# A change to a kernel

A Trainium2 kernel in raw Bass for eight cores. Each change is traced through the code before it is run; then its result is given, and at the end why.

## The inputs

From the reference program:

~~~python
D_MODEL = 2048
BATCH = 8
SEQ = 2048
DEPTH = 4
CHUNK = 64
QBLK = 128
EPS = 1e-6
A_HEADS = 8
A_NOPE = 128
A_ROPE = 64
A_VDIM = 128
A_QLORA = 512
A_KVLORA = 256
ROPE_THETA = 10000.0
B_HEADS = 8
B_HDIM = 128
B_PREV = 8
B_BAND = (B_PREV + 1) * CHUNK
REL_CLIP = 128
SG_WIDTH = D_MODEL
SG_GROUPS = 8
SG_LEN = 128
A_WIDTH = A_HEADS * A_VDIM
B_WIDTH = B_HEADS * B_HDIM
AB_WIDTH = A_WIDTH + B_WIDTH
AB_IN = A_QLORA + A_KVLORA + A_ROPE + 3 * B_WIDTH + AB_WIDTH
N_EVEN = (DEPTH + 1) // 2
N_ODD = DEPTH // 2
kernel_name = "hybrid_mla_bandattn_gmlp_sandwich_adaln"
def setup_inputs(seed: int = 0) -> dict:
    key = jax.random.key(seed)
    ks = jax.random.split(key, 20)
    f32 = jnp.float32
    nrm = lambda k, shp, s: jax.random.normal(k, shp, f32) * s
    return {
        "x": nrm(ks[0], (BATCH, SEQ, D_MODEL), 1.0),
        "c": nrm(ks[1], (BATCH, D_MODEL), 1.0),
        "w_mod": nrm(ks[2], (DEPTH, D_MODEL, 3 * D_MODEL), 0.5 * D_MODEL ** -0.5),
        "b_mod": nrm(ks[3], (DEPTH, 3 * D_MODEL), 0.01),
        "g_pre": 1.0 + nrm(ks[4], (DEPTH, D_MODEL), 0.05),
        "g_post": 1.0 + nrm(ks[5], (DEPTH, D_MODEL), 0.05),
        "ab_w_in": nrm(ks[6], (N_EVEN, D_MODEL, AB_IN), D_MODEL ** -0.5),
        "a_g_q": 1.0 + nrm(ks[7], (N_EVEN, A_QLORA), 0.05),
        "a_w_uq": nrm(ks[8], (N_EVEN, A_QLORA, A_HEADS * (A_NOPE + A_ROPE)), A_QLORA ** -0.5),
        "a_g_kv": 1.0 + nrm(ks[9], (N_EVEN, A_KVLORA), 0.05),
        "a_w_ukv": nrm(ks[10], (N_EVEN, A_KVLORA, A_HEADS * (A_NOPE + A_VDIM)), A_KVLORA ** -0.5),
        "b_rel_bias": nrm(ks[11], (N_EVEN, B_HEADS, 2 * REL_CLIP + 1), 0.5),
        "ab_w_out": nrm(ks[12], (N_EVEN, AB_WIDTH, D_MODEL), AB_WIDTH ** -0.5),
        "sg_w_in": nrm(ks[13], (N_ODD, D_MODEL, 3 * SG_WIDTH), D_MODEL ** -0.5),
        "sg_ln_g": 1.0 + nrm(ks[14], (N_ODD, SG_WIDTH), 0.05),
        "sg_ln_b": nrm(ks[15], (N_ODD, SG_WIDTH), 0.01),
        "sg_w_s": nrm(ks[16], (N_ODD, SG_GROUPS, SG_LEN, SG_LEN), 0.5 * SG_LEN ** -0.5),
        "sg_b_s": 1.0 + nrm(ks[17], (N_ODD, SG_GROUPS, SG_LEN), 0.05),
        "sg_w_out": nrm(ks[18], (N_ODD, SG_WIDTH, D_MODEL), SG_WIDTH ** -0.5),
    }
~~~

## The kernel

This version passes the check below. Parts that the changes do not touch are left out, as marked.

~~~python
import numpy as np
from contextlib import ExitStack
import concourse.bass as bass
import concourse.mybir as mybir
from concourse.bass_utils import run_bass_kernel_spmd
F32 = mybir.dt.float32
BF16 = mybir.dt.bfloat16
AF = mybir.ActivationFunctionType
ALU = mybir.AluOpType
S = 2048
D = 2048
DEPTH = 4
EPS = 1e-6
# ... lines 14 to 24 stand in the diff
        self.w = {}
        self.r = {}
        self.pr = {}
        self.ow = (None, 0)
        self.closed = False
# ... lines 30 to 33 left out
class Prog:
    NS = 16
    def __init__(self, nc, es):
        self.nc = nc
        self.sem = {e: es.enter_context(nc.semaphore("s_" + e)) for e in CE}
# ... lines 39 to 54 left out
    def _publish(self, r, w, wp, key, val):
# ... lines 56 to 64 left out
        for t in wp:
            if t.closed:
# ... lines 67 to 69 left out
                t.closed = False
            else:
                if t.w.get(key, 0) < val:
                    t.w[key] = val
# ... lines 74 to 79 stand in the diff
            if xs:
                mine = [t for t in (*w, *wp) if t.psum]
                r = [t for t in r if not t.psum]
                wp = [t for t in wp if not t.psum]
                w = [t for t in w if not t.psum] + xs
                for t in xs:
                    for d_ in (t.w, t.r, t.pr):
                        for k, v in d_.items():
                            if k != eng and waits.get(k, 0) < v:
                                waits[k] = v
                own = waits.get(eng)
# ... lines 91 to 104 left out
        for t in wp:
            _merge(waits, t.r)
            if not t.closed:
                _merge(waits, t.pr)
        if eng == "pe":
            waits.pop("pe", None)
        elif xs:
# ... lines 112 to 123 left out
            else:
                waits.pop(eng, None)
        if dma:
# ... lines 127 to 130 left out
            if self.dval[q][slot] > 0:
                waits[key] = max(waits.get(key, 0), self.dval[q][slot])
            self.dval[q][slot] += 16
            self._publish(r, w, wp, key, self.dval[q][slot])
            inc = (self.dsem[q][slot], 16)
# ... lines 136 to 157 left out
        self.stream[eng].append((waits, fn, inc))
    def emit(self, eng, e):
        seen = {}
        for waits, fn, inc in self.stream[eng]:
            for k, v in waits.items():
# ... lines 163 to 170 left out
def build(depth=DEPTH):
    Tok.ALL = []
    nc = bass.Bass("TRN2", target_bir_lowering=False)
    def din(name, shape, dt=F32):
        return nc.dram_tensor(name, list(shape), dt, kind="ExternalInput").ap()
# ... lines 176 to 180 left out
    b_mod = din("b_mod", [4, 6144])
    g_pre = din("g_pre", [4, D])
    g_post = din("g_post", [4, D])
# ... lines 184 to 200 left out
    XS = [dscr("XA", [S, D], F32), dscr("XB", [S, D], F32)]
    MODROW = dscr("MODROW", [4, 3, D], F32)
    VR = dscr("VR", [S, D], F32)
    es = ExitStack()
# ... lines 205 to 218 stand in the diff
        ccol_t = sb("ccol_t", [128, 16], F32)
        P = Prog(nc, es)
# ... lines 221 to 227 stand in the diff
        st2_t = [Tok("st2_%d" % i) for i in range(16)]
        X_t = {id(XS[0]): [Tok("XA%d" % i) for i in range(16)], id(XS[1]): [Tok("XB%d" % i) for i in range(16)],
               id(out): [Tok("out%d" % i) for i in range(16)], id(x_in): [Tok("xin%d" % i) for i in range(16)]}
        MR_t = [[Tok("MR%d_%d" % (l, k)) for k in range(3)] for l in range(4)]
        VR_t = [Tok("VR%d" % i) for i in range(16)]
        def gt(r, ks, ts_):
# ... lines 234 to 244 stand in the diff
            return Wb(a, n).bitcast(F32)
        def WT(a, n):
            return Wt[a:a + n]
        def bank(b):
            return PS[:, b * 512:(b + 1) * 512]
        def mm(o, lhsT, rhs, start, stop, r, w, sig, skip=False):
            if skip:
                P.op("pe", lambda e: e.matmul(o, lhsT, rhs, start=start, stop=stop, skip_group_check=True), r=r, w=w, sig=sig)
            else:
                P.op("pe", lambda e: e.matmul(o, lhsT, rhs, start=start, stop=stop), r=r, w=w, sig=sig)
        def act(o, i, func, r, w=(), wp=(), bias=None, scale=None, accum=None):
            kw = {}
            if bias is not None:
                kw["bias"] = bias
            if scale is not None:
                kw["scale"] = scale
            if accum is not None:
                kw["accum_out"] = accum
            P.op("act", lambda e: e.activation(out=o, in_=i, func=func, **kw), r=r, w=w, wp=wp)
# ... lines 264 to 268 left out
        def stt(eng, o, i0, sc, i1, op0, op1, r, w=(), wp=()):
            P.op(eng, lambda e: e.scalar_tensor_tensor(o, i0, sc, i1, op0, op1), r=r, w=w, wp=wp)
        def tt(eng, o, i0, i1, op, r, w=(), wp=()):
            P.op(eng, lambda e: e.tensor_tensor(o, i0, i1, op), r=r, w=w, wp=wp)
        def cp(eng, o, i, r, w=(), wp=()):
            P.op(eng, lambda e: e.tensor_copy(o, i), r=r, w=w, wp=wp)
        def recip(o, i, r, w=(), wp=()):
            P.op("dve", lambda e: e.reciprocal(o, i), r=r, w=w, wp=wp)
        def mset(eng, o, val, w=(), wp=()):
            P.op(eng, lambda e: e.memset(o, val), w=w, wp=wp)
        def dma(q, o, i, r=(), w=(), wp=()):
            P.op(q, lambda e: e.dma_start(out=o, in_=i), r=r, w=w, wp=wp, dma=True)
        def dmaT(o, i, r=(), w=(), wp=()):
            P.op("sp", lambda e: e.dma_start_transpose(out=o, in_=i), r=r, w=w, wp=wp, dma=True)
# ... lines 283 to 291 left out
        def tile(t):
            return slice(t * 128, (t + 1) * 128)
        def rstd_of(c, s_, n, k=0):
# ... lines 295 to 297 left out
        def wload(view, src, toks):
            dma("pool", view, src.rearrange("(k p) c -> p k c", p=128), w=toks)
        def strip_rows(v):
            return v.rearrange("(j c) -> j c", c=512).unsqueeze(1).to_broadcast([4, 32, 512])
# ... lines 302 to 327 stand in the diff
            dma("sp", ccol_t[:], ccol[:, :], wp=[c_t])
# ... lines 329 to 335 stand in the diff
        def xbuf(t):
            k, a = XB_[(t + 2) % 3]
            return (Rf(a, 8), RT(a, 8)) if k == "R" else (Wf(a, 8), WT(a, 8))
# ... lines 339 to 344 left out
        def h_scale(x, xt, ht, htt):
            c, s_ = newst()
            act(ht, x, AF.Square, r=xt, w=s_ + htt, accum=st[:, c:c + 1])
            rs = rstd_of(c, s_, D)
            stt("dve", x, x, rs, Rf(A_KB, 8), ALU.mult, ALU.mult, r=xt + s_ + RT(A_KB, 8), w=xt)
# ... lines 350 to 356 stand in the diff
            def chain_a(t):
                bs = 4 * (t % 2)
                ps = PS[:, bs * 512:(bs + 4) * 512]
                pt = PS_t[bs:bs + 4]
                x, xt = xbuf(t)
                c, s_ = newst()
# ... lines 363 to 366 left out
                dma("sp", Xnext[tile(t), :], x, r=xt, w=[X_t[id(Xnext)][t]])
# ... lines 368 to 375 left out
            loadx(2)
            if not last:
                load_ab(l + 1)
# ... lines 379 to 388 stand in the diff
                        loadx(t + 3)
                else:
                    if t >= 1:
                        chain_b(t - 1)
                        if t + 2 < 16:
# ... lines 394 to 399 stand in the diff
        def load_lowrank_rest(i):
            wload(Wb(0, 10).rearrange("p (k c) -> p k c", c=320), ab_w_in[i, :, 512:832], WT(0, 10))
            for kc in range(4):
                dma("pool", Wb(12 + kc, 1).rearrange("p (h c) -> p h c", c=64),
                    a_w_uq[i, kc * 128:(kc + 1) * 128, :].rearrange("p (h c) -> p h c", c=192)[:, :, 128:192], w=WT(12 + kc, 1))
        def cq_tile(t, hr, yr, wcq, wcqt, late=None):
# ... lines 406 to 409 left out
            ch, q = 1 + k // 3, k % 3
            sg = G[yr][:, ch, q * 512:(q + 1) * 512]
            sgt = gt(yr, [ch], range(4 * q, 4 * q + 4))
            c, s_ = newst()
# ... lines 414 to 422 left out
        def ckv_pass(hr, yr):
            Y = G[yr]
# ... lines 425 to 454 left out
            def qr(t):
# ... lines 456 to 458 left out
                sv, svt = stage(16, t)
# ... lines 460 to 472 left out
            for t in range(16):
                ckv(t)
                qr(t)
                if t % 4 == 3:
# ... lines 477 to 480 left out
                    sv, svt = stage(8, t)
                    put(sv, svt, 0, Y[:, 8, cols], w=gt(yr, [8], ts4))
                    put(sv, svt, 1, Rb(24, 4)[:, cols], w=RT(24 + t // 4, 1))
                    put(sv, svt, 2, Y[:, 10, cols], w=gt(yr, [10], ts4))
                    put(sv, svt, 3, Y[:, 11, cols], w=gt(yr, [11], ts4))
# ... lines 486 to 492 stand in the diff
            ROPE_C = [3, 5, 7, 9]
            def ldw(n):
                if n < 8:
# ... lines 496 to 503 left out
            def ldv(p):
                wload(Wb(24, 8).rearrange("p (k c) -> p k c", c=256), w_in[:, 2880 + p * 256:2880 + (p + 1) * 256], WT(24, 8))
            def ldtb(m):
                a = 24 + 2 * (m % 2)
# ... lines 508 to 522 stand in the diff
                else:
                    cp("dve", o, bank(b)[:, cols], r=[PS_t[b]], w=w)
            def group(items, done):
                st_ = {}
                fs = []
                def mk(k, f):
# ... lines 529 to 535 stand in the diff
                            fb["busy"] = None
                    return run
                for k, (f, c) in enumerate(items):
                    fs.append((mk(k, f), c))
                return fs
            def proj(nkc, wv, wt, rhs, tg, done):
                def one(kc):
                    def f(b, last):
                        rv, rt = rhs(kc, tg)
                        mm(bank(b), wv[:, kc, :], rv, kc == 0, last, r=wt + rt, w=[PS_t[b]], sig=last)
                    return f
                return group([(one(kc), 1.0) for kc in range(nkc)], done)
# ... lines 548 to 551 left out
            def rhs_ckv(kc, tg):
                if kc == 0:
                    return Y[:, 8, tg * 512:(tg + 1) * 512], gt(yr, [8], range(4 * tg, 4 * tg + 4))
                return Rb(24, 4)[:, tg * 512:(tg + 1) * 512], RT(24 + tg, 1)
            def tgs(tg):
                return slice(tg * 512, (tg + 1) * 512)
# ... lines 558 to 582 stand in the diff
                    wa = 16 + 8 * (n % 2)
                    if which == "q":
                        wv, wt, nkc, rhs = Wb(wa + 4, 1).rearrange("p (k c) -> p k c", c=128), WT(wa + 4, 1), 4, rhs_cq
                    else:
                        wv, wt, nkc, rhs = Wb(wa + 5, 1).rearrange("p (k c) -> p k c", c=256)[:, :, 0:128], WT(wa + 5, 1), 2, rhs_ckv
                else:
                    wa = 4 * (n % 2) + (0 if which == "q" else 8)
                    wv, wt, nkc, rhs = Wb(wa, 4).rearrange("p (k c) -> p k c", c=128), WT(wa, 4), 16, rhs_h
                eng = "dve"
                def done(b):
                    evac(eng, Rb(a, 4)[:, tgs(tg)], b, slice(0, 512), RT(a + tg, 1))
                return proj(nkc, wv, wt, rhs, tg, done)
            def va_fill(n, tg):
                wa = 16 + 8 * (n % 2)
                wv = Wb(wa + 5, 1).rearrange("p (k c) -> p k c", c=256)[:, :, 128:256]
                vv, vt = vbuf(n)
                items = []
                for j in range(4):
                    for kc in range(2):
                        def f(b, last, j=j, kc=kc):
                            t = 4 * tg + j
                            if kc == 0:
                                lv, lt = Y[:, 8, tile(t)], gt(yr, [8], [t])
                            else:
                                lv, lt = Rb(24, 4)[:, tile(t)], RT(24 + tg, 1)
# ... lines 608 to 614 stand in the diff
                items = []
                for j in range(2):
                    for kc in range(16):
                        def f(b, last, j=j, kc=kc):
                            t = 2 * t2 + j
                            mm(bank(b)[:, j * 256:(j + 1) * 256], H[:, kc, tile(t)], wv[:, kc, :], kc == 0, kc == 15,
                               r=gt(hr, [kc], [t]) + WT(24, 8), w=[PS_t[b]], sig=last)
                        items.append((f, 0.55))
# ... lines 623 to 671 stand in the diff
                    a = 8 * (k % 2)
                    return Wb(a, 8), WT(a, 8)
                return RG[yr][:, 12 * 2048:14 * 2048], gt(yr, [12, 13], T16)
            def m_load():
                k = mstate["load"]
                mstate["load"] += 1
                buf, toks = mbuf(k)
                mod_load(*mq[k], buf, toks)
            def m_mm():
                k = mstate["mm"]
                mstate["mm"] += 1
# ... lines 683 to 689 stand in the diff
                    for kt in range(4 * g + 4):
# ... lines 691 to 697 stand in the diff
                        if u < 4:
                            tiles.append((t_, 0, 128 * (u + 1), u))
                        else:
                            tiles.append((t_, 128 * (u - 4), 512, u))
                return tiles
            jobs = []
            for n in range(16):
                for g in range(4):
                    tl = head_tiles(n, g)
                    for idx, tl_ in enumerate(tl):
                        jobs.append((n, g, idx, len(tl), tl_))
            def ptb(k):
                a = 28 + k % 8
# ... lines 711 to 717 stand in the diff
                qa, ka = qbuf(n), kbuf(n)
                q_, k_ = Rb(qa, 4), Rb(ka, 4)
                if n < 8:
                    rc = ROPE_C[n // 2]
                    kc = 10 + n % 2
# ... lines 723 to 727 left out
                else:
# ... lines 729 to 731 left out
                    if kind >= 4:
                        nb_ = min(256, c1 - c0)
                        tt("dve", bank(b)[:, c0:c0 + nb_], bank(b)[:, c0:c0 + nb_], tb[:, 0:nb_], ALU.add, r=RT(a, 2), w=[PS_t[b]])
                    elif kind == 3:
                        tt("dve", bank(b)[:, 0:128], bank(b)[:, 0:128], tb[:, 256:384], ALU.add, r=RT(a, 2), w=[PS_t[b]])
                    act(pt[:, c0:c1], ps, AF.Exp, r=[PS_t[b]], w=ptt, scale=128.0 ** -0.5)
# ... lines 738 to 763 stand in the diff
                if n < 6 and n_a:
                    if min(n_a, (n * 40 + hj) * n_a // 230) > mstate["mm"]:
                        m_mm()
                        if mstate["load"] < n_a:
                            m_load()
                elif len(mq) and 7 <= n <= 10:
                    third = n_head[n] // 3
                    done = mstate["mm"] - n_a - 2 * (n - 7)
                    if mstate["load"] == mstate["mm"] and (done == 0 or done == 1 and hj >= third + 6):
                        m_load()
                    elif mstate["load"] > mstate["mm"] and (done == 0 and hj >= third + 4 or done == 1 and hj >= 2 * third + 6):
                        m_mm()
            ldw(0)
            ldw(1)
# ... lines 778 to 786 stand in the diff
            cur[0] = -1
            nj = len(jobs)
            n_head = [40] * 8 + [28] * 8
            for x in range(nj + LA):
                if x < nj:
                    n = jobs[x][0]
# ... lines 793 to 798 stand in the diff
                            ldw(n + 2)
                        if n >= 7 and n % 2 == 1 and n < 15:
                            ldv((n + 1 - 8) // 2)
                        if 7 <= n < 15:
                            ldtb(n + 1 - 8)
                        if n + 1 < 8:
# ... lines 805 to 810 stand in the diff
                    hj += 1
                    poll(n, hj)
                    while fl and em < tot * hj / n_head[n]:
# ... lines 814 to 825 stand in the diff
        def odd_layer(i, l, hr, mods, next_wcq):
            yr = 1 - hr
            H, Y = G[hr], G[yr]
# ... lines 829 to 840 left out
            tk = {"tmp": 0, "stage": 0}
            def tmpb():
# ... lines 843 to 858 stand in the diff
                    for j in range(8):
                        fc = half * 8 + j
                        g = fc // 2
                        stt("dve", E[:, fc, :], bank(b)[:, (g % 4) * 128:(g % 4 + 1) * 128], lnb[:, fc:fc + 1], bsr[:, g * 128:(g + 1) * 128],
                            ALU.mult, ALU.add, r=[PS_t[b]] + lt + bsrt, wp=Et)
            bank_st = [Tok("bst%d" % t) for t in range(16)]
            def v_tile(cg, t):
                b = nb()
                a = 16 * (cg % 2)
                wv = Wb(a, 16).rearrange("p (k c) -> p k c", c=512)
                for kc in range(16):
                    mm(bank(b), H[:, kc, tile(t)], wv[:, kc, :], kc == 0, kc == 15, r=gt(hr, [kc], [t]) + WT(a, 16), w=[PS_t[b]], sig=(kc == 15))
                s_, stt_ = tmpb()
                act(s_, bank(b), AF.Copy, r=[PS_t[b]], w=stt_)
                dma("sp", VR[tile(t), cg * 512:(cg + 1) * 512], s_, r=stt_, wp=[VR_t[t]])
# ... lines 874 to 884 left out
            def v_load(t):
                a = 8 + 8 * (t % 2)
                dma("sp", Rf(a, 8), VR[tile(t), :], r=[VR_t[t]], w=RT(a, 8))
            def v_norm(t):
                a = 8 + 8 * (t % 2)
                va = 24 + 4 * (t % 2)
                act(Rb(va, 4), Rf(a, 8), AF.Identity, r=RT(a, 8) + [st2_t[t]], w=RT(va, 4), bias=st2[:, 2 * t + 1:2 * t + 2], scale=st2[:, 2 * t:2 * t + 1])
# ... lines 892 to 947 left out
            mq = list(mods)
            state = {"load": 0, "mm": 0, "mix": 0, "vl": 0, "vn": 0}
# ... lines 950 to 969 left out
            for p in range(12):
                nm = per[p] if mq else 0
# ... lines 972 to 974 left out
                if not nm and p < 11:
                    next_weights(p)
                steps = 16 if p < 4 else 8
# ... lines 978 to 984 stand in the diff
                        todo -= 1
                        if todo == 0 and p < 11:
# ... lines 987 to 1008 stand in the diff
                            unit(2 * pr + s // 4, s % 4)
                        else:
                            unit(2 * pr + s % 2, s // 2)
# ... lines 1012 to 1032 left out
        def startup():
            hr, yr = 0, 1
# ... lines 1035 to 1045 left out
                dma("sp", x, x_in[tile(t), :], r=[X_t[id(x_in)][t]], w=xt)
# ... lines 1047 to 1084 left out
        def whole():
            startup()
            Xcur = x_in
            hr = 0
            for l in range(depth):
                yr = 1 - hr
                i = l // 2
                last = l + 1 == depth
                Xnext = out if last else XS[(l + 1) % 2]
                if l % 2 == 0:
                    mods = []
# ... lines 1096 to 1101 left out
                    if l:
                        late = []
                        for t in range(16):
                            cq_tile(t, hr, yr, G[yr][:, :, 1536:2048], lambda kc: gt(yr, [kc], range(12, 16)), late)
                        for f in late:
# ... lines 1107 to 1117 stand in the diff
                    if not last:
                        def nw(r):
                            wload(G[r][:, :, 1536:2048], ab_w_in[i + 1, :, 0:512], gt(r, T16, range(12, 16)))
                    odd_layer(i, l, hr, mods, nw)
                    if not last:
                        load_lowrank_rows(i + 1)
                    def wo(cg, n):
# ... lines 1125 to 1131 stand in the diff
                Xcur = Xnext
        whole()
        fin_ = {}
# ... lines 1135 to 1137 left out
        with nc.Block() as block:
            @block.tensor
            def _(e):
                P.emit("pe", e)
            @block.scalar
            def _(e):
                P.emit("act", e)
            @block.vector
            def _(e):
                P.emit("dve", e)
            @block.gpsimd
            def _(e):
                P.emit("pool", e)
            @block.sync
            def _(e):
# ... lines 1153 to 1166 left out
    idx = np.minimum(cc - kk + 128, 256)
# ... lines 1168 to 1174 left out
    half = 32
# ... lines 1176 to 1208 left out
    res = run_bass_kernel_spmd(nc, in_maps, core_ids=list(range(8)))
    return np.stack([np.asarray(r["out"]) for r in res.results], axis=0).astype(np.float32)
~~~

## The check

Each version is built for the chip and then run in the instruction-level simulator with its race detector on. The run must end, and the outputs must be finite and agree with the reference within bounds. A version can fail by a data race, a semaphore race, a deadlock, NaN or inf, wrong values, a read of memory that it has not written, or a refusal by the build. The simulator fills memory that was never written with NaN and refuses most reads of bytes that still belong to an earlier tile.

## Change 1, to the kernel above

~~~diff
--- before.py
+++ after.py
@@ -14,11 +14,12 @@
 NEG = -30000.0
 CE = ("pe", "act", "dve", "pool")
 class Tok:
-    __slots__ = ("name", "w", "r", "closed", "pr", "psum", "ow")
+    __slots__ = ("name", "w", "r", "closed", "pr", "psum", "ow", "al")
     ALL = []
     def __init__(self, name, psum=False):
         self.name = name
         self.psum = psum
+        self.al = ()
         self.reset()
         Tok.ALL.append(self)
     def reset(self):
@@ -74,6 +75,9 @@
     def op(self, eng, fn, r=(), w=(), wp=(), sig=True, dma=False):
         self.nops += 1
         waits = {}
+        r = [u for t in r for u in (t, *t.al)]
+        w = [u for t in w for u in (t, *t.al)]
+        wp = [u for t in wp for u in (t, *t.al)]
         mine = ()
         if eng != "pe":
             xs = [t for t in (*r, *w, *wp) if t.psum]
@@ -205,14 +209,13 @@
     with es:
         def sb(name, shape, dt):
             return es.enter_context(nc.sbuf_tensor(name, list(shape), dt))
-        RG = [sb("RG0", [128, 32768], BF16), sb("RG1", [128, 32768], BF16)]
-        G = [RG[r][:].rearrange("p (k t) -> p k t", t=2048) for r in range(2)]
+        RG = [sb("RG0", [128, 32800], BF16), sb("RG1", [128, 32800], BF16)]
+        G = [RG[r][:, 0:32768].rearrange("p (k t) -> p k t", t=2048) for r in range(2)]
         W = sb("W", [128, 16384], BF16)
-        R = sb("R", [128, 11 * 2048], BF16)
+        R = sb("R", [128, 11 * 2048 + 32], BF16)
         PS = es.enter_context(nc.psum_tensor("PS", [128, 4096], F32))
         csrep = sb("csrep", [128, 512], BF16)
         acc = sb("acc", [128, 512], F32)
-        ones = sb("ones", [128, 128], BF16)
         st = sb("st", [128, 64], F32)
         st2 = sb("st2", [128, 32], F32)
         crep_t = sb("crep_t", [128, 16], F32)
@@ -221,7 +224,12 @@
         GT = [[[Tok("G%d_%d_%d" % (r, k, t)) for t in range(16)] for k in range(16)] for r in range(2)]
         Wt = [Tok("W%d" % i) for i in range(32)]
         Rt = [Tok("R%d" % i) for i in range(44)]
+        V_t = [Tok("V%d" % i) for i in range(8)]
+        GX_t = [Tok("GX%d" % i) for i in range(2)]
         PS_t = [Tok("PS%d" % i, psum=True) for i in range(8)]
+        O_t = [Tok("O%d" % i, psum=True) for i in range(6)]
+        PS_t[6].al = tuple(O_t[0:3])
+        PS_t[7].al = tuple(O_t[3:6])
         c_t = Tok("consts")
         acc_t = Tok("acc")
         st_t = [Tok("st%d" % i) for i in range(8)]
@@ -234,11 +242,19 @@
             return [GT[r][k][t] for k in ks for t in ts_]
         T16 = range(16)
         def Rb(a, n):
-            return R[:, a * 512:(a + n) * 512]
+            x = 32 if a >= 24 else 0
+            assert a >= 24 or a + n <= 24
+            return R[:, a * 512 + x:(a + n) * 512 + x]
         def Rf(a, n):
             return Rb(a, n).bitcast(F32)
         def RT(a, n):
-            return Rt[a:a + n]
+            ks = []
+            for k in range(a, a + n):
+                if 16 <= k < 24:
+                    ks += V_t[(k - 16) * 1024 // 1032:((k - 15) * 1024 - 1) // 1032 + 1]
+                else:
+                    ks.append(Rt[k])
+            return list(dict.fromkeys(ks))
         def Wb(a, n):
             return W[:, a * 512:(a + n) * 512]
         def Wf(a, n):
@@ -302,26 +318,33 @@
         def mod_load(l, k, s, buf, toks):
             wload(buf.rearrange("p (k c) -> p k c", c=2048), w_mod[l, s * 256:(s + 1) * 256, k * 2048:(k + 1) * 2048], toks)
         def mod_mm(l, k, s, buf, toks, b, gtile, gtoks):
-            if s == 0:
+            if gtile is None and s == 0:
                 dma("sp", acc[:], strip_rows(b_mod[l, k * 2048:(k + 1) * 2048]), w=[acc_t])
-            if s == 5:
-                if k == 1:
-                    dma("sp", gtile, strip_rows(g_pre[l]), w=gtoks)
-                elif k == 2:
-                    dma("sp", gtile, strip_rows(g_post[l]), w=gtoks)
+            if gtile is not None and s == 3:
+                dma("sp", gtile, strip_rows(b_mod[l, k * 2048:(k + 1) * 2048]), w=gtoks)
             bv = buf.rearrange("p (k c) -> p k c", c=2048)
             for q in range(2):
                 kc = 2 * s + q
                 for j in range(4):
                     mm(bank(b)[32 * j:32 * j + 32, :], csrep[:, kc * 32:kc * 32 + 32], bv[:, q, j * 512:(j + 1) * 512], q == 0, q == 1,
                        r=toks + [c_t], w=[PS_t[b]], sig=(q == 1))
-            tt("dve", acc[:], acc[:], bank(b), ALU.add, r=[PS_t[b], acc_t], w=[acc_t])
+            if gtile is not None and s == 0:
+                cp("dve", acc[:], bank(b), r=[PS_t[b]], w=[acc_t])
+            else:
+                tt("dve", acc[:], acc[:], bank(b), ALU.add, r=[PS_t[b], acc_t], w=[acc_t])
+            if gtile is not None and s == 5:
+                tt("dve", acc[:], acc[:], gtile, ALU.add, r=[acc_t] + gtoks, w=[acc_t])
+                if k:
+                    dma("sp", gtile, strip_rows(g_pre[l] if k == 1 else g_post[l]), w=gtoks)
             if s == 7:
+                res, rest = (acc[:], [acc_t]) if gtile is None else (gtile, gtoks)
                 if k == 1:
-                    stt("dve", acc[:], acc[:], 1.0, gtile, ALU.add, ALU.mult, r=[acc_t] + gtoks, w=[acc_t])
+                    stt("dve", gtile, acc[:], 1.0, gtile, ALU.add, ALU.mult, r=[acc_t] + gtoks, w=gtoks)
                 elif k == 2:
-                    tt("dve", acc[:], acc[:], gtile, ALU.mult, r=[acc_t] + gtoks, w=[acc_t])
-                dma("sp", MODROW[l, k].rearrange("(j c) -> j c", c=512), acc[0:128:32, :], r=[acc_t], w=[MR_t[l][k]])
+                    tt("dve", gtile, acc[:], gtile, ALU.mult, r=[acc_t] + gtoks, w=gtoks)
+                elif gtile is not None:
+                    cp("dve", gtile, acc[:], r=[acc_t], w=gtoks)
+                dma("sp", MODROW[l, k].rearrange("(j c) -> j c", c=512), res[0:128:32, :], r=rest, w=[MR_t[l][k]])
         def rep_row(v):
             return v.unsqueeze(0).to_broadcast([128, v.shape[0]])
         def consts():
@@ -329,7 +352,6 @@
             dma("sp", crep_t[:], crep[:, :], wp=[c_t])
             act(ccol_t[:], ccol_t[:], AF.Silu, r=[c_t], w=[c_t])
             cp("dve", csrep[:].rearrange("p (k c) -> p k c", c=32), ccol_t[:].unsqueeze(2).to_broadcast([128, 16, 32]), r=[c_t], w=[c_t])
-            mset("dve", ones[:], 1.0, wp=[c_t])
         A_KB, B_KB = 8, 16
         XB_ = [("R", 24), ("R", 32), ("W", 16)]
         HT_ = [("R", 40), ("W", 24)]
@@ -350,7 +372,7 @@
         def h_shift(x, xt, ht, htt, hr, t):
             tt("dve", ht, x, Rf(B_KB, 8), ALU.add, r=xt + RT(B_KB, 8), w=htt)
             dmaT(G[hr][:, :, tile(t)], ht, r=htt, w=gt(hr, T16, [t]))
-        def boundary(l, yr, ychunk, wout, corder, Xcur, Xnext, last):
+        def boundary(l, yr, wout, corder, Xcur, Xnext, last, begun=None):
             def loadx(t):
                 x, xt = xbuf(t)
                 dma("sp", x, Xcur[tile(t), :], r=[X_t[id(Xcur)][t]], w=xt)
@@ -379,10 +401,8 @@
             for t in range(16):
                 bs = 4 * (t % 2)
                 for cg in corder:
-                    for n in range(16):
-                        wv, wt = wout(cg, n)
-                        mm(bank(bs + cg), G[yr][:, ychunk(n), tile(t)], wv, n == 0, n == 15,
-                           r=[GT[yr][ychunk(n)][t]] + wt, w=[PS_t[bs + cg]], sig=(n == 15))
+                    for n in range(begun.get(cg, 0) if begun and t == 0 else 0, 16):
+                        out_mm(yr, wout, t, cg, n)
                 chain_a(t)
                 if last:
                     if t + 3 < 16:
@@ -394,6 +414,10 @@
                             loadx(t + 2)
             if not last:
                 chain_b(15)
+        def out_mm(yr, wout, t, cg, n):
+            b = 4 * (t % 2) + cg
+            wv, wt = wout(cg, n)
+            mm(bank(b), G[yr][:, n, tile(t)], wv, n == 0, n == 15, r=[GT[yr][n][t]] + wt, w=[PS_t[b]], sig=(n == 15))
         def load_lowrank_rows(i):
             dma("sp", Wf(28, 2), rep_row(a_g_q[i]), w=WT(28, 2))
             dma("sp", Wf(30, 1), rep_row(a_g_kv[i]), w=WT(30, 1))
@@ -486,7 +510,7 @@
                     sv, svt = stage(16, t)
                     for j in range(4):
                         put(sv, svt, j, Y[:, 3 + 2 * j, cols], w=gt(yr, [3 + 2 * j], ts4))
-        def even_layer(i, l, hr, mods, lowrank):
+        def even_layer(i, l, hr, mods, lowrank, wout):
             yr = 1 - hr
             H, Y = G[hr], G[yr]
             w_in = ab_w_in[i]
@@ -508,15 +532,28 @@
                 v = Rf(a, 2)[:, 0:384]
                 dma("sp", v, tb43[i, m], w=RT(a, 2))
                 ts("dve", v, v, crep_t[:, i * 8 + m:i * 8 + m + 1], 128.0 ** 0.5, ALU.subtract, ALU.mult, r=RT(a, 2) + [c_t], w=RT(a, 2))
-            fb = {"busy": None, "last": 7}
+            SB, FB = 3, 0
+            fb = {"busy": None, "last": 2}
+            gk = {"k": 0}
+            later = []
+            def flush(pred):
+                k = 0
+                while k < len(later):
+                    if pred(later[k]):
+                        later.pop(k)[2]()
+                    else:
+                        k += 1
             def falloc():
-                b = 13 - fb["last"]
+                b = (fb["last"] + 1) % 3
                 if fb["busy"] == b:
-                    b = 13 - b
+                    b = (b + 1) % 3
                 fb["last"] = b
-                return b
-            REC, MTM = (40, 2), (42, 2)
-            gk = {"k": 0}
+                flush(lambda e: e[1] == FB + b)
+                return FB + b
+            def tick():
+                for e in later:
+                    e[0] -= 1
+                flush(lambda e: e[0] <= 0)
             def evac(eng, o, b, cols, w):
                 if eng == "act":
                     act(o, bank(b)[:, cols], AF.Copy, r=[PS_t[b]], w=w)
@@ -529,7 +566,7 @@
                     def run():
                         if k == 0:
                             st_["b"] = falloc()
-                            fb["busy"] = st_["b"]
+                            fb["busy"] = st_["b"] - FB
                         f(st_["b"], k == len(items) - 1)
                         if k == len(items) - 1:
                             done(st_["b"])
@@ -558,25 +595,39 @@
             def gate_fill(n, tg):
                 a = 16 + 8 * (n % 2) if n < 8 else 16 + 4 * (n % 2)
                 wv = Wb(a, 4).rearrange("p (k c) -> p k c", c=128)
+                items = []
+                for j in range(4):
+                    for kc in range(16):
+                        def f(b, last, t=4 * tg + j, j=j, kc=kc):
+                            mm(bank(b)[:, j * 128:(j + 1) * 128], H[:, kc, tile(t)], wv[:, kc, :], kc == 0, kc == 15,
+                               r=gt(hr, [kc], [t]) + WT(a, 4), w=[PS_t[b]], sig=last)
+                        items.append((f, 0.26))
                 def done(b):
-                    a = 36 + 2 * (gk["k"] % 2)
+                    ta = 36 + 2 * (gk["k"] % 2)
                     gk["k"] += 1
-                    th, tht = Rf(a, 2), RT(a, 2)
-                    act(th, bank(b), AF.Exp, r=[PS_t[b]], w=tht, scale=-1.0)
-                    act(th, th, AF.Ln, r=tht, w=tht, bias=1.0)
-                    act(th, th, AF.Exp, r=tht, w=tht, scale=-1.0)
-                    tt("dve", Y[:, n, tgs(tg)], th, bank(b), ALU.mult, r=[PS_t[b]] + tht, w=gt(yr, [n], range(4 * tg, 4 * tg + 4)))
-                return proj(16, wv, WT(a, 4), rhs_h, tg, done)
+                    th, tht = Rf(ta, 2), RT(ta, 2)
+                    act(th, bank(b), AF.Tanh, r=[PS_t[b]], w=tht, scale=0.5)
+                    later.append([6, b, lambda: stt("dve", Y[:, n, tgs(tg)], th, 1.0, bank(b), ALU.add, ALU.mult, r=[PS_t[b]] + tht,
+                                                    w=gt(yr, [n], range(4 * tg, 4 * tg + 4)))])
+                return group(items, done)
             def qbuf(n):
                 return 4 * (n % 2)
             def kbuf(n):
                 return 8 + 4 * (n % 2)
             def vbuf(n):
+                p = n % 2
                 if n >= 8 and (n - 8) % 4 < 2:
-                    ch = 14 + n % 2
-                    return Y[:, ch, :].rearrange("p (t d) -> p t d", d=128), lambda t: gt(yr, [ch], [t])
-                a = 16 + 4 * (n % 2)
-                return Rb(a, 4).rearrange("p (t d) -> p t d", d=128), lambda t: RT(a + t // 4, 1)
+                    c0 = 14 * 2048 + 2064 * p
+                    lin = gt(yr, [14, 15], T16) + [GX_t[yr]]
+                    def vt(t):
+                        o = 2064 * p + 129 * t
+                        return lin[o // 128:(o + 128) // 128 + 1]
+                    return RG[yr][:, c0:c0 + 2064].rearrange("p (t d) -> p t d", d=129), vt
+                c0 = 8192 + 2064 * p
+                return R[:, c0:c0 + 2064].rearrange("p (t d) -> p t d", d=129), lambda t: [V_t[4 * p + t // 4]]
+            def twos(n):
+                vv, vt = vbuf(n)
+                mset("dve", vv[:, :, 128:129], 2.0, w=list(dict.fromkeys(x for t in T16 for x in vt(t))))
             def qk_fill(n, which, tg):
                 a = qbuf(n) if which == "q" else kbuf(n)
                 if n < 8:
@@ -608,7 +659,7 @@
                             mm(bank(b)[:, j * 128:(j + 1) * 128], lv, wv[:, kc, :], kc == 0, kc == 1, r=lt + WT(wa + 5, 1), w=[PS_t[b]], sig=last)
                         items.append((f, 0.35))
                 def done(b):
-                    evac("dve", vv[:, 4 * tg:4 * tg + 4, :], b, slice(0, 512), [x for j in range(4) for x in vt(4 * tg + j)])
+                    cp("dve", vv[:, 4 * tg:4 * tg + 4, 0:128], bank(b).rearrange("p (t d) -> p t d", d=128), r=[PS_t[b]], wp=[V_t[4 * (n % 2) + tg]])
                 return group(items, done)
             def vb_fill(p, t2):
                 wv = Wb(24, 8).rearrange("p (k c) -> p k c", c=256)
@@ -623,49 +674,53 @@
                 def done(b):
                     for x in range(2):
                         vv, vt = vbuf(8 + 2 * p + x)
-                        o = vv[:, 2 * t2:2 * t2 + 2, :]
+                        o = vv[:, 2 * t2:2 * t2 + 2, 0:128]
                         i_ = bank(b).rearrange("p (j x d) -> p j x d", x=2, d=128)[:, :, x, :]
-                        w = vt(2 * t2) + vt(2 * t2 + 1)
+                        w = list(dict.fromkeys(vt(2 * t2) + vt(2 * t2 + 1)))
                         if x == 0:
-                            act(o, i_, AF.Copy, r=[PS_t[b]], w=w)
+                            act(o, i_, AF.Copy, r=[PS_t[b]], wp=w)
                         else:
-                            cp("dve", o, i_, r=[PS_t[b]], w=w)
+                            cp("dve", o, i_, r=[PS_t[b]], wp=w)
                 return group(items, done)
             def fill_a(n):
                 fs = []
+                if n == 0:
+                    for tg in range(4):
+                        fs += gate_fill(n, tg)
+                    for tg in range(4):
+                        fs += qk_fill(n, "q", tg) + qk_fill(n, "k", tg) + va_fill(n, tg)
+                    return fs
                 for tg in range(4):
-                    fs += qk_fill(n, "q", tg)
-                for tg in range(4):
-                    fs += qk_fill(n, "k", tg)
-                for tg in range(4):
-                    fs += va_fill(n, tg)
-                for tg in range(4):
-                    fs += gate_fill(n, tg)
+                    fs += qk_fill(n, "q", tg) + gate_fill(n, tg) + qk_fill(n, "k", tg) + va_fill(n, tg)
                 return fs
             def fill_b(n):
                 m = n - 8
                 fs = []
+                if n == 8:
+                    fs.append((lambda: (twos(8), twos(9)), 0.0))
                 if m % 2 == 1:
                     for t2 in range(4, 8):
                         fs += vb_fill(m // 2, t2)
-                if n == 15:
-                    for tg in range(4):
-                        fs += qk_fill(n, "q", tg) + qk_fill(n, "k", tg) + gate_fill(n, tg)
-                        fs.append((lambda tg=tg: load_wout(tg), 0.0))
-                    return fs
                 for tg in range(4):
                     fs += qk_fill(n, "q", tg) + qk_fill(n, "k", tg)
-                if m % 2 == 0:
-                    for t2 in range(0, 4):
-                        fs += vb_fill(m // 2, t2)
-                for tg in range(4):
+                    if m % 2 == 0:
+                        fs += vb_fill(m // 2, tg)
                     fs += gate_fill(n, tg)
+                    if n == 15:
+                        fs.append((lambda tg=tg: load_wout(tg), 0.0))
+                return fs
+            def fill_out():
+                fs = []
+                for cg in range(3):
+                    for nn in range(15):
+                        fs.append((lambda cg=cg, nn=nn: out_mm(yr, wout, 0, cg, nn), 1.0))
                 return fs
             def load_wout(cg):
                 wload(H[:, :, tgs(cg)], ab_w_out[i, :, tgs(cg)], gt(hr, T16, range(4 * cg, 4 * cg + 4)))
             mq = list(mods)
             mstate = {"load": 0, "mm": 0}
             n_a = max(0, len(mq) - 8)
+            assert all(e[1] for e in mq[:n_a]) and not any(e[1] for e in mq[n_a:])
             cur = [-1]
             def mbuf(k):
                 if k < n_a:
@@ -683,7 +738,10 @@
                 buf, toks = mbuf(k)
                 assert k >= n_a or cur[0] < 6
                 b = falloc()
-                mod_mm(*mq[k], buf, toks, b, Wf(30, 2), WT(30, 2))
+                if mq[k][1]:
+                    mod_mm(*mq[k], buf, toks, b, Wf(30, 2), WT(30, 2))
+                else:
+                    mod_mm(*mq[k], buf, toks, b, None, None)
             def head_tiles(n, g):
                 tiles = []
                 if n < 8:
@@ -691,7 +749,7 @@
                         c0 = 0 if kt < 4 * g else (kt - 4 * g) * 128
                         tiles.append((kt, c0, 512, "d" if kt >= 4 * g else ""))
                 else:
-                    for u in [4, 5, 6, 7, 3, 0, 1, 2]:
+                    for u in [4, 3, 5, 6, 7, 2, 1, 0] if g else [4, 5, 6, 7]:
                         t_ = 4 * g - 4 + u
                         if t_ < 0:
                             continue
@@ -711,7 +769,7 @@
                 return Rb(a, 1), RT(a, 1)
             def s_stage(x):
                 n, g, idx, nt, (kt, c0, c1, kind) = jobs[x]
-                b = x % 3
+                b = SB + x % 3
                 pt, ptt = ptb(x)
                 ps = bank(b)[:, c0:c1]
                 qs = slice(g * 512 + c0, g * 512 + c1)
@@ -738,26 +796,38 @@
                     if kind < 4:
                         mset("dve", pt[0:64, c1 - 64:c1], 0.0, w=ptt)
             fins = []
+            qlast = {}
+            for n, g, idx, nt, (kt, c0, c1, kind) in jobs:
+                for j in range(c0 // 128, c1 // 128):
+                    qlast[n, g, j] = idx
+            def slot(n, g, j):
+                k = j if n < 8 or g == 0 else 3 - j
+                s_ = (4 * (4 * n + g) + k) % 6
+                return PS[:, (6 + s_ // 3) * 512 + (s_ % 3) * 129:(6 + s_ // 3) * 512 + (s_ % 3) * 129 + 129], O_t[s_]
             def pv_stage(x):
                 n, g, idx, nt, (kt, c0, c1, kind) = jobs[x]
-                ob = 3 + g % 2
                 pt, ptt = ptb(x)
                 vv, vt = vbuf(n)
-                mm(bank(ob)[:, c0:c1], vv[:, kt, :], pt[:, c0:c1], idx == 0, idx == nt - 1, r=vt(kt) + ptt, w=[PS_t[ob]], sig=True)
-                for y in ([] if idx < 2 else [x - 2, x - 1, x] if idx == 2 else [x]):
-                    _, _, idy, _, (_, d0, d1, _) = jobs[y]
-                    pj, pjt = ptb(y)
-                    mm(bank(5)[:, d0:d1], ones[:], pj[:, d0:d1], idy == 0, idy == nt - 1, r=pjt + [c_t], w=[PS_t[5]], sig=True)
-                if idx == nt - 1:
-                    fins.append((x + 1, n, g, ob))
-            def fin(n, g, ob):
-                rec, rt = Rf(*REC), RT(*REC)
-                m_, mt = Rf(*MTM), RT(*MTM)
-                act(rec, bank(5), AF.Ln, r=[PS_t[5]], w=rt)
-                act(rec, rec, AF.Exp, r=rt, w=rt, scale=-1.0)
-                yt = gt(yr, [n], range(4 * g, 4 * g + 4))
-                tt("dve", m_, rec, Y[:, n, tgs(g)], ALU.mult, r=rt + yt, w=mt)
-                tt("dve", Y[:, n, tgs(g)], bank(ob), m_, ALU.mult, r=[PS_t[ob]] + mt, w=yt)
+                for j in range(c0 // 128, c1 // 128):
+                    o, ot = slot(n, g, j)
+                    last = idx == qlast[n, g, j]
+                    mm(o, pt[:, j * 128:(j + 1) * 128], vv[:, kt, :], idx == 0, last, r=vt(kt) + ptt, w=[ot],
+                       sig=last or j == c1 // 128 - 1, skip=True)
+                    if last:
+                        fins.append((x + 1, n, g, j))
+            def fin(n, g, j):
+                o, ot = slot(n, g, j)
+                k = (4 * (4 * n + g) + j) % 16
+                rec, rt = st2[:, k:k + 1], [st2_t[k]]
+                sa = 40 + (4 * n + g) % 4
+                sv, svt = Rb(sa, 1), RT(sa, 1)
+                recip(rec, o[:, 128:129], r=[ot], w=rt)
+                stt("dve", sv[:, j * 128:(j + 1) * 128], o[:, 0:128], rec, Y[:, n, tile(4 * g + j)], ALU.mult, ALU.mult,
+                    r=[ot, GT[yr][n][4 * g + j]] + rt, wp=svt)
+                nfin[n, g] = nfin.get((n, g), 0) + 1
+                if nfin[n, g] == 4:
+                    dmaT(Y[:, n, tgs(g)].rearrange("p (t d) -> p t d", d=128), sv, r=svt, w=gt(yr, [n], range(4 * g, 4 * g + 4)))
+            nfin = {}
             def poll(n, hj):
                 if fb["busy"] is not None:
                     return
@@ -778,9 +848,13 @@
             lowrank()
             for k in range(min(2, n_a)):
                 m_load()
+            twos(0)
+            twos(1)
             for f, c in fill_a(0):
                 f()
-            LA = 3
+                tick()
+            flush(lambda e: True)
+            LA = 4
             fl = []
             tot = em = 0.0
             hj = 0
@@ -793,6 +867,7 @@
                     if n != cur[0]:
                         while fl:
                             fl.pop(0)[0]()
+                            tick()
                         cur[0] = n
                         hj = 0
                         if n + 2 < 16:
@@ -805,6 +880,9 @@
                             fl = fill_a(n + 1)
                         elif n + 1 < 16:
                             fl = fill_b(n + 1)
+                        else:
+                            flush(lambda e: True)
+                            fl = fill_out()
                         tot = sum(c for _, c in fl)
                         em = 0.0
                     s_stage(x)
@@ -814,12 +892,16 @@
                         f, c = fl.pop(0)
                         f()
                         em += c
+                        tick()
                         poll(n, hj)
                 if x >= LA:
                     pv_stage(x - LA)
                     while fins and (fins[0][0] <= x - LA or x == nj + LA - 1):
                         fin(*fins.pop(0)[1:])
             assert mstate["mm"] == len(mq)
+            while fl:
+                fl.pop(0)[0]()
+            return {0: 15, 1: 15, 2: 15}
         def wv_load(i, cg):
             a = 16 * (cg % 2)
             wload(Wb(a, 16).rearrange("p (k c) -> p k c", c=512), sg_w_in[i, :, 2048 + cg * 512:2048 + (cg + 1) * 512], WT(a, 16))
@@ -843,16 +925,19 @@
                 k = 2 * (tk["tmp"] % 3)
                 tk["tmp"] += 1
                 return Rf(k, 2), RT(k, 2)
-            def setup():
+            def setup(part):
+                bsr, bsrt = Rf(8, 4), RT(8, 4)
+                on, ont = Rb(24, 1)[:, 0:128], RT(24, 1)
+                if part:
+                    return setup2(bsr, bsrt, on, ont)
                 dma("sp", lng, lng_col[:, i * 16:(i + 1) * 16], w=lt)
                 dma("sp", lnb, lnb_col[:, i * 16:(i + 1) * 16], wp=lt)
                 dma("pool", raw, sg_w_s[i].rearrange("g i j -> i g j"), w=rawt)
                 mset("dve", raw[0:64, :, 64:128], 0.0, wp=rawt)
                 dmaT(wsT, Rb(42, 2), r=rawt, w=wst)
-                bsr, bsrt = Rf(8, 4), RT(8, 4)
                 dma("sp", bsr, rep_row(sg_b_s[i]), w=bsrt)
-                on, ont = Rb(24, 1)[:, 0:128], RT(24, 1)
                 mset("dve", on, 1.0, w=ont)
+            def setup2(bsr, bsrt, on, ont):
                 for half in range(2):
                     b = nb()
                     mm(bank(b), on, Rb(40, 2)[:, half * 512:(half + 1) * 512], True, True, r=ont + wst, w=[PS_t[b]], sig=True)
@@ -978,7 +1063,7 @@
                 todo = nm
                 for s in range(steps):
                     fr = s / steps
-                    if todo and fr >= (0.3, 0.45, 0.6)[nm - todo]:
+                    if todo and fr >= ((0.3, 0.45, 0.6) if p else (0.5, 0.65))[nm - todo]:
                         m_mm()
                         if nm == 3 and todo == 3:
                             m_load(p)
@@ -987,22 +1072,18 @@
                             next_weights(p)
                     if p < 4:
                         v_tile(p, s)
-                        if p == 0 and s == 12:
-                            setup()
+                        if p == 0 and s in (6, 15):
+                            setup(s == 15)
                         if p == 3:
                             if s == 2:
                                 v_load(0)
                                 v_load(1)
-                            if s == 6:
-                                v_norm(0)
-                            if s >= 7 and s % 2 == 1 and state["mix"] < 16:
-                                t = state["mix"]
-                                if t + 1 < 16:
-                                    v_norm(t + 1)
-                                mix(t)
-                                if t + 2 < 16:
-                                    v_load(t + 2)
-                                state["mix"] += 1
+                            if s >= 7 and s % 2 == 1:
+                                v_norm((s - 7) // 2)
+                                if s >= 9:
+                                    mix((s - 9) // 2)
+                                    v_load((s - 9) // 2 + 2)
+                                    state["mix"] += 1
                     else:
                         pr = p - 4
                         if pr < 7:
@@ -1107,11 +1188,12 @@
                             f()
                         dma("sp", Rf(0, 4), ropec[:, :], w=RT(0, 4))
                         dma("sp", Rf(4, 4), ropes[:, :], w=RT(4, 4))
-                    even_layer(i, l, hr, mods, lambda: ckv_pass(hr, yr))
+                    def wo(cg, n):
+                        return G[hr][:, n, cg * 512:(cg + 1) * 512], gt(hr, [n], range(4 * cg, 4 * cg + 4))
+                    begun = even_layer(i, l, hr, mods, lambda: ckv_pass(hr, yr), wo)
                     if not last:
                         wv_load(i, 0)
-                    boundary(l, yr, lambda n: n, lambda cg, n: (G[hr][:, n, cg * 512:(cg + 1) * 512], gt(hr, [n], range(4 * cg, 4 * cg + 4))),
-                             (0, 1, 2, 3), Xcur, Xnext, last)
+                    boundary(l, yr, wo, (0, 1, 2, 3), Xcur, Xnext, last, begun)
                 else:
                     mods = [] if last else [(l + 1, k, s) for k in (1, 0, 2) for s in range(8)]
                     nw = None
@@ -1125,7 +1207,7 @@
                         if cg < 3:
                             return G[hr][:, n, cg * 512:(cg + 1) * 512], gt(hr, [n], range(4 * cg, 4 * cg + 4))
                         return Wb(n, 1), WT(n, 1)
-                    boundary(l, yr, lambda n: n, wo, (3, 0, 1, 2), Xcur, Xnext, last)
+                    boundary(l, yr, wo, (3, 0, 1, 2), Xcur, Xnext, last)
                     if not last:
                         load_lowrank_rest(i + 1)
                 hr = yr
~~~

### Trace

1. Hunks in order.
- `Tok.al` and `op`: a token expands to its aliases.
- RG grows to 32800 columns and R by 32; `ones` is removed.
- New tokens `V_t`, `GX_t`, `O_t[0:6]`, aliased from `PS_t[6]` and `PS_t[7]`.
- `Rb` shifts by 32 for a ≥ 24; `RT` maps units 16..23 onto `V_t`.
- `mod_mm`: `gtile` carries the bias, then the gain, then the result.
- `boundary` calls `out_mm` and skips the chunks in `begun`.
- `falloc` rotates over banks 0..2; new `later`, `flush`, `tick`.
- `gate_fill`: token-major output, Tanh, deferred `stt`.
- `vbuf` has 129 columns per tile; `twos` writes 2.0 in column 128.
- V evacuations use `wp`; fills are reordered; new `fill_out`.
- `head_tiles` has a new order; score banks are `SB + x % 3` = 3..5.
- `slot`, `pv_stage`, `fin`: six 129-column slots in banks 6 and 7, result through `dmaT`.
- `LA = 4`; odd layer: `setup` split, mix schedule moved; `whole` passes `wo` and `begun`.

2. Slot geometry. `s_ = (4 * (4 * n + g) + k) % 6`, bank `6 + s_ // 3`, columns `(s_ % 3) * 129` onward. Three slots take 387 of 512 fp32 columns, so each output lies inside one bank. For n=0:
- g=0: slots 0,1,2 in bank 6, slot 3 in bank 7.
- g=1: slots 4,5 in bank 7, slots 0,1 in bank 6.
- g=2: slots 2,3,4,5.
- g=3: slots 0,1,2,3.

Every group therefore has at least two accumulators in one bank, all on 128 partitions.

3. Are the start flags safe with shared banks? The call is `mm(o, pt[...], vv[:, kt, :], idx == 0, last, ..., skip=True)`, so every j of job idx 0 carries start. The Trainium skill, "PSUM — Partial Sum Buffer", states that a matmul with the first flag clears the written-bits of the whole 2 KiB bank on the quadrants it writes. A later matmul without the flag overwrites where the bit is clear, and no error is raised. The same page says matmuls complete in program order.

Run n=0, g=0, with jobs kt=0..3 and c0 = 0, 128, 256, 384:
- idx 0: j=0 starts, writes slot 0, last. j=1 starts, clears bank 6, writes slot 1. j=2 starts, clears bank 6 again, writes slot 2. j=3 starts in bank 7.
- Bits now set in bank 6: slot 2 only.
- idx 1: j=1 has no start and its bits are clear, so it overwrites slot 1. j=2 and j=3 accumulate.
- `qlast[0,0,1]` = 1, so query tile 1 ends with key tile 1 alone; key tile 0 is lost from both the numerator and the sum column.

For g=1, idx 0 writes slots 4,5,0,1. Slot 5's start clears slot 4 and slot 1's start clears slot 0, so j=0 and j=2 lose key tile 0 at idx 1. The simulator follows these bits. `skip=True` passes `skip_group_check=True`, so the group check is switched off for exactly these matmuls. The error is certain on every schedule.

4. Is the result finite? After the overwrite, column 128 holds 2·Σp over the remaining keys. The remaining keys always include some that the query sees, so the sum is positive and `recip` is finite. The output is a softmax over the wrong key set. For query tile 1, most of the visible keys are dropped, which is a large error and not rounding. Band heads show the same: for g ≥ 1 idx 0 is u=4 with columns 0..512, four starts in a row.

5. Does a bank conflict come first? `fin` reads slot `ot` on DVE while PE may still write another slot of the same bank, and the two hold different `O_t` tokens. Run x by hand with `LA = 4`:
- `pv_stage(0)` appends `(1, 0, 0, 0)`; `fin` fires after `pv_stage(1)`.
- `recip(rec, o[:, 128:129], r=[ot])` waits only for the writer of `O_t[0]`, job 0's j=0 matmul.
- The matmuls for slots 1 and 2 of jobs 0 and 1, and slot 2 of job 2, carry `w=[O_t[1]]` or `w=[O_t[2]]`.
- Aliases run one way, from `PS_t[6]` to `O_t`; `O_t[i].al` is `()`, so nothing expands to a bank-wide token.

Hence no printed wait orders the DVE read of slot 0 against PE writes to slots 1 and 2 in bank 6. The PSUM page cited in step 3 states that two engines on one bank and quadrant collide even at disjoint columns. The start of a new group is also unordered against DVE reads of neighbouring slots: at g=1 the start on slot 4 waits on `O_t[4]` only, while `fin` for slot 3 is issued after it. The bytes themselves are disjoint and each slot's reuse is ordered by its own token. Parts of `op` (lines 91 to 104, 112 to 123) are left out. The conflict is real on the chip; whether the detector tracks banks or bytes, the Trainium skill does not say.

6. Gate groups in one bank. `gate_fill` runs j outermost, and each j finishes its 16 matmuls before the next start, so cleared bits belong to finished columns whose data stays. A `mod_mm` allocation that lands on a bank with a pending gate runs `flush(lambda e: e[1] == FB + b)` first. Numerically, (tanh(z/2)+1)·z = 2·silu(z), and the 2.0 column halves it.

7. V layout. In R, V covers columns 8192..12320, and `Rb(24)` now starts at 12288+32 = 12320, so they abut. In RG, 28672 + 4128 = 32800 equals the new width. For `vt`, p=1, t=15 gives o = 3999 and indices 31..32, the last being `GX_t`. `twos(0)` and `twos(1)` follow `lowrank()`; heads 10 and 11 reuse those columns; `twos(8)`, `twos(9)` head `fill_b(8)`. Whether the mod buffer on chunks 12, 13 overlaps: it ends at 28672, where V begins.

8. `fill_out` uses banks 0..2 for t=0 with nn = 0..14, and `boundary` resumes at n=15 without start. Entries in `later` are flushed just before. `poll` issues no `m_mm` at n=15, so no `falloc` reuses those banks. Chunk 14 is read at fill item 15 of 45, near hj = 10. Head 14's g=0 `dmaT` into tile 0 is issued well before head 15 begins, and `GT[yr][n][0]` orders the read after it.

9. `mod_mm` with `gtile`: copy at s=0, bias load at s=3, add at s=5, gain load after it, product at s=7; all go through `gtoks`. The k=0 entries pass `None` and keep the bias in `acc`. In the odd layer, the p=3 loop norms tiles 0..4, mixes 0..3 and loads 0..5. The continuation is in lines left out. `setup2` at s=15 reads `Rf(8, 4)` before `v_load(0)` at p=3 overwrites it under the same tokens.

10. Operands in `fin`: `stt` has one PSUM tensor input, a pointer scalar in SBUF and an SBUF bf16 input. `dmaT` moves bf16 into SBUF from SP. SBUF changes by +192 −256 bytes.

11. Weighing. The repeated start flag of step 3 corrupts attention in the first head on every schedule, gives finite numbers, and has the group check disabled. The bank sharing of step 5 would be met during the run and would be reported earlier if the detector works per bank, but it involves disjoint bytes with per-slot ordering, so its report is possible rather than certain. The forecast is wrong finite values, with a PSUM bank conflict as the alternative.

Verdict before the run: it gives wrong values (chance of passing: 6 in 100).

### Result

The version failed with a data race.

~~~text
PsumBankConflict: PSUM bank conflict (core 0): DVE READ(PS) and the earlier PE WRITE(PS) both use PSUM bank 6, partitions 0-31, and nothing orders them: the earlier instruction is PE instruction #1082 and engine DVE is only synchronized with PE instructions through #1065.
Prior Instruction I-1271 :  PE Matmult out=[dt.float32@PS_set+3330:[[4096, 128], [1, 129]]] in=[dt.bfloat16@R_set+8321:[[22560, 128], [1, 129]], dt.bfloat16@R_set+15136:[[22560, 128], [1, 128]]] start_tensor_calc=False stop_tensor_calc=False tile_size=(128, 128) tile_position=(0, 0) 
Current Instruction I-40110 : DVE Reciprocal out=[dt.float32@st2_set:[[32, 128], [1, 1]]] in=[dt.float32@PS_set+3200:[[4096, 128], [1, 1]]]  update:S[s_dve]++1
~~~

## Trying a fix

Step 5 found it: column 3200 is slot 0's sum, read by DVE synchronized through PE #1065; column 3330 is slot 2, written by PE #1082. Both share bank 6, so `slot` must return the bank's token. Step 3's repeated starts are mended too: one per bank and group.

~~~diff
--- before.py
+++ after.py
@@ -804,5 +804,5 @@
                 k = j if n < 8 or g == 0 else 3 - j
                 s_ = (4 * (4 * n + g) + k) % 6
-                return PS[:, (6 + s_ // 3) * 512 + (s_ % 3) * 129:(6 + s_ // 3) * 512 + (s_ % 3) * 129 + 129], O_t[s_]
+                return PS[:, (6 + s_ // 3) * 512 + (s_ % 3) * 129:(6 + s_ // 3) * 512 + (s_ % 3) * 129 + 129], PS_t[6 + s_ // 3]
             def pv_stage(x):
                 n, g, idx, nt, (kt, c0, c1, kind) = jobs[x]
@@ -812,5 +812,6 @@
                     o, ot = slot(n, g, j)
                     last = idx == qlast[n, g, j]
-                    mm(o, pt[:, j * 128:(j + 1) * 128], vv[:, kt, :], idx == 0, last, r=vt(kt) + ptt, w=[ot],
+                    first = idx == 0 and (j == 0 or slot(n, g, j - 1)[1] is not ot)
+                    mm(o, pt[:, j * 128:(j + 1) * 128], vv[:, kt, :], first, last, r=vt(kt) + ptt, w=[ot],
                        sig=last or j == c1 // 128 - 1, skip=True)
                     if last:
~~~

Every slot read and write now carries its bank's token, so DVE and PE are ordered per bank; every `pv_stage` ends with a signal, and every wait names an operation traced earlier, so no wait should close a cycle. Each group's slots fall into two contiguous bank runs, and idx 0 covers all four j, so one start per run clears the bits and the other slots overwrite. Left-out lines of `op` and the odd layer may still hide a second fault. Chance of passing: 76 in 100.

The patched version passed the check.

The run confirms that ordering by bank clears the reported conflict and that no second fault stops the version; it was not run on a chip. One start per bank and group was not tested alone, so that hunk rests on the argument in step 3. It is a cure: the order added is what sharing a bank requires. It gives up overlap between `fin` and matmuls into sibling slots. The `O_t` aliases remain and can go.

## Why change 1 failed

The rule comes from the message and from the Trainium skill, "PSUM — Partial Sum Buffer", which agree: two engines on one bank and quadrant must be ordered, even at disjoint columns. The earlier kernel was protected by its bank tokens: the matmuls carried `w=[PS_t[ob]]` and `w=[PS_t[5]]`, and `fin` read under the same tokens. The change gave each slot of a bank its own `O_t` token instead. By that page, a chip raises a collision error and the reader mostly gets wrong data when the accesses overlap (not run).

The trace in hindsight. Step 5 found the reported pair but left open whether the detector tracks banks or bytes. Step 11 went wrong in calling the report "possible rather than certain": it assumed unchecked that disjoint bytes might escape the detector. The check runs with a race detector, and the PSUM page says to guard by bank and quadrant, not by address. `r=[ot]` against `w=[ot]` of a sibling slot lacks the wait on every schedule, and the first `fin` comes long before outputs are compared.

Step 3's repeated start agrees with the PSUM page, but its wrong values were not seen in a run: the bank conflict stopped the failing version first, and the patched version mends both at once.

Corrections: in step 9, "all go through `gtoks`" is too wide: the copy at s=0 uses only `PS_t[b]` and `acc_t`. The printed call that passes `None` for k=0 is the even layer's; the odd layer's call is left out.

To carry over. When a change gives parts of one PSUM bank separate dependency tokens, check that any two accesses by different engines to that bank and quadrant, reads included, are ordered one way or the other, whatever columns they touch. A missing wait of this kind is met during the run and ranks ahead of wrong final values.
